# A change to a kernel

A Trainium2 kernel in Tile. Each change is traced through the code before it is run; then its result is given, and at the end why.

## The inputs

From the reference program:

~~~python
D_MODEL = 1024
BATCH = 1
SEQ = 1024
DEPTH = 1
D_MIX = D_MODEL
D_MLSTM = D_MIX // 2
N_MLSTM_HEADS = 4
MLSTM_HEAD_DIM = D_MLSTM // N_MLSTM_HEADS
D_NA = D_MIX - D_MLSTM
N_NA_HEADS = 8
NA_HEAD_DIM = D_NA // N_NA_HEADS
GRID_W = 64
WIN_H_MAX = 8
WIN_W = 16
CHUNK = 128
CONV_W = 3
N_GATE = 4 * N_MLSTM_HEADS
D_FF = 4 * D_MODEL
D_PLE = 256
RMS_EPS = 1e-6
SPLITS = (D_MLSTM, D_MLSTM, D_MLSTM, D_MLSTM, N_GATE, D_NA, D_NA, D_NA)
D_IN_PROJ = sum(SPLITS)
kernel_name = "hybrid_mlstm_natten_block"
_first_inputs = setup_inputs
_narrow_inputs = setup_inputs
~~~

The reference program's inputs, by name, type and shape:

~~~text
x: float32 [1, 1024, 1024]
p: float32 [1, 1, 1024, 256]
norm1_g: float32 [1, 1024]
w_in: float32 [1, 1024, 3600]
conv_w: float32 [1, 3, 1024]
conv_b: float32 [1, 1024]
gate_b: float32 [1, 16]
mlstm_norm_g: float32 [1, 4, 128]
q_norm_g: float32 [1, 8, 64]
k_norm_g: float32 [1, 8, 64]
rpb: float32 [1, 8, 15, 31]
w_out: float32 [1, 1024, 1024]
norm2_g: float32 [1, 1024]
w_ff1: float32 [1, 1024, 4096]
w_ff2: float32 [1, 4096, 1024]
ple_norm_g: float32 [1, 1024]
w_ple_gate: float32 [1, 1024, 1024]
w_ple_up: float32 [1, 256, 1024]
~~~

## The kernel

This version passes the check below. Parts that the changes do not touch are left out, as marked.

~~~python
from contextlib import ExitStack, contextmanager
import numpy as np
import concourse.bacc as _bacc
import concourse.bass as bass
import concourse.tile as tile
from concourse import mybir
from concourse._compat import with_exitstack
from concourse.bass_utils import run_bass_kernel_spmd
F32 = mybir.dt.float32
F32R = mybir.dt.float32r
AF = mybir.ActivationFunctionType
ALU = mybir.AluOpType
PSUM = bass.MemoryType.PSUM
DRAM = bass.MemoryType.DRAM
P = 128
T = 1024
D = 1024
KT = 8
NB0 = 3
LAG = 3
FINI = 2
NV1 = 2
PREP0 = (1, 3, 5)
PREPU = (1, 3, 5)
FILLU = ((1, 1, 1, 1, 1, 1, 0, 0), (0, 1, 0, 1, 0, 1, 0, 1), (1, 0, 1, 0, 1, 0, 1, 0), (1,) * 8)
TBC = (1, 2, 3, 4)
ORD = ('n0', 'm1', 'n1', 'm2', 'n2', 'm3', 'n3', 'm0')
GMC = (0, 2, 3, 4, 5)
FF = 4096
NEG = -1.0e30
EPS = 1e-6
KC0 = (0, 8, 24, 40)
KW = (24, 32, 32, 24)
V_G1, V_G2, V_G3, V_CW, V_CB, V_QG, V_KG, V_NG = 0, 8, 16, 24, 48, 56, 60, 64
NVEC = 68
C_ID, C_TF, C_TB, C_MF, C_MB, C_BLK, C_CM = 0, 128, 256, 384, 512, 640, 768
NCON = 768 + KW[0] + KW[1]
@with_exitstack
def tile_block(ctx, tc, xT, pT, w_in, w_out, w_ff1, w_ff2, w_gate, w_up, vecs, gate_b, rpbp, con,
               outT, dbg=None):
    nc = tc.nc
    dbg = dbg or {}
    V, S, G, TE = nc.vector, nc.scalar, nc.gpsimd, nc.tensor
    def dump(name, ap):
        if name in dbg:
            nc.sync.dma_start(dbg[name], ap)
    cp = ctx.enter_context(tc.tile_pool(name="cp", bufs=1))
    big = ctx.enter_context(tc.tile_pool(name="big", bufs=1))
    wp_ctx = tc.tile_pool(name="wp", bufs=2)
    wp = wp_ctx.__enter__()
    dr = ctx.enter_context(tc.tile_pool(name="dr", bufs=1, space=DRAM))
    pmm = ctx.enter_context(tc.tile_pool(name="pmm", bufs=3, space=PSUM))
    def utile(name):
        return big.tile([P, T], F32R, tag="u", bufs=16, name=name)
    def utile32(name):
        return big.tile([P, T], F32, tag="u", bufs=16, name=name)
    def htile(name, dt=F32):
        return big.tile([P, T], dt, tag="h", bufs=8, name=name)
    def mmps(name):
        return pmm.tile([P, 512], F32, tag="mm", name=name)
    vec = cp.tile([P, NVEC], F32, name="vec")
    x_raw = {}
    def vcol(off, j):
        return vec[:, off + j : off + j + 1]
    cn = cp.tile([P, NCON], F32, name="cn")
    ident = cn[:, C_ID : C_ID + P]
    blk = cn[:, C_BLK : C_BLK + P]
    ones = cp.tile([P, P], F32, name="ones")
    V.memset(ones, 1.0)
    warm = cp.tile([P, 1], F32, name="warm")
    S.activation(warm, ones[:, 0:1], AF.Copy)
    mhalf = cp.tile([P, 64], F32, name="mhalf")
    V.memset(mhalf, -0.5)
    qgs = cp.tile([P, 4], F32, name="qgs")
    Rb = cp.tile([P, T], F32, name="Rb")
    vd = dr.tile([T, 512], F32, name="vd")
    ogd = dr.tile([T, 512], F32, name="ogd")
    nvd = dr.tile([4, 64, 4, 4, P], F32, name="nvd")
    qnd = [dr.tile([P, T], F32, name=f"qnd{t}") for t in range(8)]
    upd = [dr.tile([P, T], F32, name=f"upd{e}") for e in range(8)]
    mqd = [dr.tile([P, T], F32, name=f"mqd{t}") for t in range(8)]
    zd = [dr.tile([P, FF // 256, T], F32, name=f"zd{i}") for i in range(3)]
    zd.append(dr.tile([P, FF // 256, 512], F32, name="zd3"))
    Md = dr.tile([P, P], F32, name="Md")
    rnd = [dr.tile([16, P], F32, name=f"rnd{t}") for t in range(8)]
    tabI = [dr.tile([P, 30 * KW[cb]], F32, name=f"tabI{cb}") for cb in range(2)]
    tabU = [dr.tile([P, 30 * KW[cb]], F32, name=f"tabU{cb}") for cb in range(2)]
    mark = {}
    @contextmanager
    def after(*names):
        with ExitStack() as st:
            for n in names:
                st.enter_context(tc.issue_after(mark[n]))
            yield
    def split(pool, raw, n, tag, name, bufs=None, act_hi=True, lo_eng=None, hl=None):
        hi, lo = hl or [pool.tile([P, n], F32R, tag=tag + x_, name=name + x_, bufs=bufs) for x_ in "hl"]
        if act_hi:
            mark["hi"] = S.activation(hi, raw, AF.Copy).ins
        else:
            V.tensor_copy(hi, raw)
        mark["lo"] = (lo_eng or V).tensor_tensor(lo, raw, hi.bitcast(F32), op=ALU.subtract).ins
        return hi, lo
    def load_w(src, kt, n, name, pool=None, tag="w", act_hi=True, inplace=False):
        pool = pool or wp
        raw = lo = pool.tile([P, kt * n], F32R if inplace else F32, tag=tag + "r", name=name + "r", bufs=3)
        if inplace:
            raw = lo.bitcast(F32)
        mark["ld"] = nc.sync.dma_start(raw.rearrange("p (k n) -> p k n", n=n), src).ins
        hl = (pool.tile([P, kt * n], F32R, tag=tag + "h", name=name + "h"), lo) if inplace else None
        hi, lo = split(pool, raw, kt * n, tag, name, act_hi=act_hi, hl=hl)
        v = lambda t: t.rearrange("p (k n) -> p k n", n=n)
        return v(hi), v(lo)
    def wview(w, k0, k1, c0, c1):
        return w[k0 * P : k1 * P, c0:c1].rearrange("(k p) n -> p k n", p=P)
    def passes(ahi, alo, bhi, blo):
        return ((ahi, bhi), (ahi, blo), (alo, bhi))
    def sumsq_to_rstd(acc, cols, name):
        n = len(cols)
        ps = mmps(name + "ps")
        for i in range(n):
            TE.matmul(ps[:, i : i + 1], acc[:, i * P : (i + 1) * P], ones[:, 0:1], start=True, stop=True)
        ms = cp.tile([P, KT], F32, tag="ms", name=name + "ms", bufs=2)
        mark["ms"] = V.tensor_scalar(ms[:, :n], ps[:, :n], 1.0 / D, EPS, op0=ALU.mult, op1=ALU.add).ins
        rs = cp.tile([P, KT], F32, tag="rs", name=name + "rs", bufs=2)
        mark["rs"] = G.tensor_tensor(rs[:, :n], ms[:, :n], mhalf[:, :n], op=ALU.pow).ins
        return rs
    def bcast_rstd(rs, cols, name, ps_=None):
        for i0 in range(0, len(cols), 4):
            pr = (ps_ or mmps)(f"{name}R{i0}")
            for i in range(i0, i0 + 4):
                TE.transpose(pr[:, (i - i0) * P : (i - i0 + 1) * P], rs[:, i : i + 1].broadcast_to([P, P]), ident)
            S.activation(Rb[:, cols[i0] * P : (cols[i0] + 4) * P], pr, AF.Copy)
    def sw_blocks(j, h1, h2, g1, g2, ta, tb, alloc, B, own, E_=None):
        def block(nm, src, g, E_=V):
            hi, lo = alloc(nm, j)
            if g is None:
                S.activation(hi, src, AF.Copy)
                E_.tensor_tensor(lo, src, hi.bitcast(F32), op=ALU.subtract)
            else:
                S.activation(hi, src, AF.Copy, scale=g)
                V.scalar_tensor_tensor(lo, src, g, hi.bitcast(F32), op0=ALU.mult, op1=ALU.subtract)
            B[nm, j] = hi, lo
        b11, b12, b21, b22 = h1[:, 0:512], h1[:, 512:], h2[:, 0:512], h2[:, 512:]
        d1, t3, t2, t4 = ta[:, 0:512], ta[:, 512:], tb[:, 0:512], tb[:, 512:]
# ... lines 145 to 147 left out
        S.activation(t3, b12, AF.Copy, scale=g1)
        V.scalar_tensor_tensor(t3, b22, g2, t3, op0=ALU.mult, op1=ALU.subtract)
        V.scalar_tensor_tensor(t2, b11, g1, t3, op0=ALU.mult, op1=ALU.add)
# ... lines 151 to 153 left out
        G.tensor_tensor(d1, b12, b11, op=ALU.subtract)
        block("t3", t3, None)
        block("t1", d1, g1)
        V.scalar_tensor_tensor(t4, b21, g2, t2, op0=ALU.mult, op1=ALU.subtract)
        block("t4", t4, None, E_ or V)
    def sw_prep(nm, srcs, s1, E_, mid=None):
        raw = []
        for f in range(2):
            r = wp.tile([P, T], F32, tag="wr", name=f"{nm}_{f}r", bufs=3)
            mark["ld"] = nc.sync.dma_start(r.rearrange("p (k n) -> p k n", n=P), srcs[f]).ins
            raw.append(r)
        a11, a12, a21, a22 = raw[0][:, 0:512], raw[0][:, 512:], raw[1][:, 0:512], raw[1][:, 512:]
        w = {}
        def put(t_, n, names, x_):
            hi, lo = split(wp, t_, n, "w", f"{nm}_{x_}")
            v = lambda y_: y_.rearrange("p (s k n) -> p s k n", k=4, n=P)
            for i, y_ in enumerate(names):
                w[y_] = v(hi)[:, i], v(lo)[:, i]
        put(raw[0], T, ("11", "12"), "a")
        E_.tensor_tensor(s1, a21, a22, op=ALU.add)
        E_.tensor_tensor(a21, a11, a21, op=ALU.subtract)
        E_.tensor_tensor(a11, s1, a11, op=ALU.subtract)
        E_.tensor_tensor(a12, a12, a11, op=ALU.subtract)
# ... lines 177 to 182 left out
        return w
    def sw_prods(nm, w, B, z, part, ps_):
        pss = {}
        def prod(an, bn, js=range(4)):
            ps = pss.get(an)
            if ps is None:
                ps = pss[an] = ps_(f"{nm}_{an}_{bn}")
            elif js[-1] == 3:
                js = (3,)
            for j in js:
                for i, (x_, y_) in enumerate(passes(w[an][0][:, j], w[an][1][:, j], *B[bn, j])):
                    TE.matmul(ps, x_, y_, start=j == 0 and i == 0, stop=j == 3 and i == 2)
            return ps
        def add(o, a, b):
            mark["add"] = V.tensor_tensor(o, a, b, op=ALU.add).ins
        c11, c12, c21, u2 = z[0][:, 0:512], z[0][:, 512:], z[1][:, 0:512], z[1][:, 512:]
# ... lines 199 to 213 left out
    def ps_mix(pool, tag):
        def ps_(name):
            nps[0] += 1
            return mmps(name) if nps[0] % 8 in (5, 6, 7) else pool.tile([P, 512], F32, tag=tag, name=name)
        return ps_
    uhi, ulo = [], []
    gates = cp.tile([P, KT, 16], F32, name="gates")
    gk = {n: cp.tile([P, 64], F32, name=n) for n in ("aa", "MP", "wpv", "wj", "enm")}
    pj_ctx = tc.tile_pool(name="pj", bufs=2)
    pj = pj_ctx.__enter__()
    gbb = pj.tile([P, 16], F32, name="gbb", bufs=1)
    m0p_ctx = tc.tile_pool(name="m0p", bufs=5, space=PSUM)
    m0p = m0p_ctx.__enter__()
    psq = ps_mix(m0p, "m0")
    def tok_proj(c0, nm, evac, steps=None, inplace=False):
        ws = []
        for k in (0, 4):
            ws.append(load_w(wview(w_in, k, k + 4, c0, c0 + 256), 4, 256, f"{nm}_{k}", inplace=inplace))
        return (steps or tok_steps)(ws, nm, evac)
    def tok_steps(ws, nm, evac):
        for j in range(KT):
            js = slice(j * P, (j + 1) * P)
            ps = mmps(f"{nm}p{j}")
            for k in range(KT):
                wh, wl = ws[k // 4]
                for i, (a, b) in enumerate(passes(uhi[k][:, js], ulo[k][:, js], wh[:, k % 4], wl[:, k % 4])):
                    mm = TE.matmul(ps[:, :256], a, b, start=k == 0 and i == 0, stop=k == KT - 1 and i == 2)
            mark["tk"] = mm.ins
            t_ = pj.tile([P, 256], F32, tag="B", name=f"{nm}t{j}", bufs=3)
            evac(t_, ps[:, :256], j)
            yield
    def tok_halves(ws, nm, evac):
        pss = [(mmps(f"{nm}p{j}") if j > 4 else m0p.tile([P, 512], F32, tag="m0", name=f"{nm}p{j}"))[:, :256] for j in range(KT)]
        for k in range(KT):
            wh, wl = ws[k // 4]
            for j in range(KT):
                js = slice(j * P, (j + 1) * P)
                ps = pss[j]
                for i, (a, b) in enumerate(passes(uhi[k][:, js], ulo[k][:, js], wh[:, k % 4], wl[:, k % 4])):
                    TE.matmul(ps, a, b, start=k == 0 and i == 0, stop=k == KT - 1 and i == 2)
                if k == KT - 1:
                    evac(pj.tile([P, 256], F32, tag="B", name=f"{nm}t{j}", bufs=3), ps, j)
            yield
    def proj_o(q, steps=None):
        cs = slice(q * 256, (q + 1) * 256)
        def evac(t_, ps, j):
            S.activation(t_, ps, AF.Copy, scale=rs1[:, j : j + 1])
            nc.sync.dma_start(ogd[j * P : (j + 1) * P, cs], t_)
        return tok_proj(1536 + q * 256, f"o{q}", evac, steps)
    def proj_nv(q, inplace=False):
        def evac(t_, ps, j):
            S.activation(t_, ps, AF.Copy, scale=rs1[:, j : j + 1])
            r = 2 * (j % 2)
            nc.sync.dma_start(nvd[r : r + 2, :, 2 * q : 2 * q + 2, j // 2].rearrange("r c p e -> (r c) p e"),
                              t_.rearrange("t (p e) -> t p e", e=P))
        return tok_proj(3088 + q * 256, f"nv{q}", evac, inplace=inplace)
    with tc.tile_pool(name="m0", bufs=2) as m0:
        acc = wp.tile([P, T], F32, tag="wl", name="acc")
        def g0_weights(interleave):
            hi = m0.tile([P, KT, 272], F32R, tag="tmh", name="g0h")
            lo = m0.tile([P, KT, 272], F32R, tag="tml", name="g0l")
            def put(ks, cs, raw):
                S.activation(hi[:, ks, cs], raw, AF.Copy)
                V.tensor_tensor(lo[:, ks, cs], raw, hi[:, ks, cs].bitcast(F32), op=ALU.subtract)
            for k in range(0, KT, 2):
                raw = wp.tile([P, 2, 256], F32, tag="wr", name=f"g0r{k}", bufs=3)
# ... lines 280 to 283 left out
                if k == 0:
                    raw = wp.tile([P, KT, 16], F32, tag="wr", name="g0rg", bufs=3)
# ... lines 286 to 288 left out
        def load_x(k):
            xr = wp.tile([P, T], F32, tag="wh", name=f"xr{k}")
# ... lines 291 to 296 left out
            else:
                sq = wp.tile([P, T], F32, tag="wl", name=f"sq{k}")
# ... lines 299 to 303 left out
        uph = m0.tile([P, 2, T], F32R, tag="tmh", name="uph")
        upl = m0.tile([P, 2, T], F32R, tag="tml", name="upl")
        for k in range(2):
            prw = wp.tile([P, T], F32, tag="wr", name=f"praw{k}", bufs=3)
            urw = htile("uraw1") if k else wp.tile([P, T], F32, tag="wr", name="uraw0", bufs=3)
            ph = m0.tile([P, T], F32R, tag="uph", name=f"p{k}h")
            pl = m0.tile([P, T], F32R, tag="upl", name=f"p{k}l")
# ... lines 311 to 319 left out
        ups = []
        for e in range(8):
            up = htile(f"up{e}")
            es = slice(e * P, (e + 1) * P)
            for hf in range(2):
                hs = slice(hf * 512, (hf + 1) * 512)
                ps = psq(f"up{e}_{hf}") if e < 4 else m0p.tile([P, 512], F32, tag="m0", name=f"up{e}_{hf}")
# ... lines 327 to 337 left out
        def g0_mm(ps, k, j):
            js = slice(j * P, (j + 1) * P)
            for i, (a, b) in enumerate(passes(uhi[k][:, js], ulo[k][:, js], g0w[0][:, k], g0w[1][:, k])):
                TE.matmul(ps[:, :272], a, b, start=k == 0 and i == 0, stop=k == KT - 1 and i == 2)
        def v_evac(q):
            def evac(t_, ps, j):
                mark["ev"] = S.activation(t_, ps, AF.Copy, scale=rs1[:, j : j + 1]).ins
                nc.sync.dma_start(vd[j * P : (j + 1) * P, q * 256 : (q + 1) * 256], t_)
            return evac
        pss = [m0p.tile([P, 512], F32, tag="m0", name=f"tmp0_{j}") for j in range(5)]
# ... lines 348 to 356 left out
        for j in range(8):
            v_evac(0)(pj.tile([P, 256], F32, tag="B", name=f"v0t{j}", bufs=3), pss[j][:, :256], j)
# ... lines 359 to 361 left out
    def run(it, n=None):
        for i, _ in enumerate(it):
            if n is not None and i == n - 1:
                return
    qk_m, na, B1 = {}, {}, {}
    with tc.tile_pool(name="pq", bufs=1) as pq:
        def t_alloc(nm, j):
            t_ = pq.tile([P, 2, 512], F32R, tag="b", bufs=16, name=f"u{nm}_{j}")
            return t_[:, 0], t_[:, 1]
        def t_blocks(j):
            xs = []
            for s in range(2):
                k = j + 4 * s
                xs.append(htile(f"x{k}"))
                nc.sync.dma_start(xs[s], xT[k * P : (k + 1) * P, :])
                for h_ in range(2):
                    hs = slice(h_ * 512, (h_ + 1) * 512)
                    B1[f"{s + 1}{h_ + 1}", j] = uhi[k][:, hs], ulo[k][:, hs]
            sw_blocks(j, xs[0], xs[1], vcol(V_G1, j), vcol(V_G1, j + 4), htile(f"ta{j}"), htile(f"tb{j}"), t_alloc, B1, False)
        def qk_prep(c):
            pr, na_ = int(ORD[c][1]), ORD[c][0] == "n"
            cols = [(2064 if na_ else 0) + 512 * i + pr * P for i in range(2)]
            s1 = pq.tile([P, 512], F32, tag="s1", name=f"s1q_{c}")
            return sw_prep(f"wq{c}", [wview(w_in, 0, 8, c0, c0 + P) for c0 in cols], s1, V if c == 0 else G)
        def finish_m(h, z, E_):
            for isk in range(2):
                t, r = 2 * h + isk, z[isk]
# ... lines 389 to 400 left out
                else:
                    qk_m[t] = y
        def finish_n(pr, z, E_):
            for isk in range(2):
                t, r = 2 * pr + isk, z[isk]
                E_.tensor_tensor(r, r, Rb, op=ALU.mult)
                nc.sync.dma_start(qnd[t], r)
                sq = htile(f"nsq{t}")
                S.activation(sq, r, AF.Square)
                na[t] = sq
        def na_ssq(t):
            sq = na[t]
            pss = mmps(f"ns{t}")
            for c in range(8):
                TE.matmul(pss[:, c:16:8], sq[:, c * P : (c + 1) * P], blk[:, 0:P:64], start=True, stop=True)
            ms = cp.tile([P, 16], F32, tag="nms", name=f"nms{t}", bufs=2)
            V.tensor_scalar(ms, pss[:, 0:16], 1.0 / 64, EPS, op0=ALU.mult, op1=ALU.add)
            G.tensor_tensor(ms, ms, mhalf[:, 0:16], op=ALU.pow)
            na[t] = ms
        def na_store(t):
            pst = mmps(f"nt{t}")
            TE.transpose(pst[:16, 0:P], na[t], ident)
            rT = pj.tile([P, 256], F32, tag="B", name=f"nrT{t}", bufs=3)[:16, :P]
            V.tensor_copy(rT, pst[:16, 0:P])
            nc.sync.dma_start(rnd[t], rT)
        def tables():
            for cb in range(2):
                kw = KW[cb]
                tu = pq.tile([P, 960], F32, tag="tu", name=f"tu{cb}", bufs=1)[:, : 30 * kw].rearrange("p (a s b) -> p a s b", s=2, b=kw)
# ... lines 430 to 446 left out
        def gate_math():
# ... lines 448 to 498 left out
            MP = gk["MP"]
# ... lines 500 to 512 left out
            MW = sc_[0:P, 896:1024]
# ... lines 514 to 529 left out
            MT_ = pj.tile([P, 256], F32, tag="B", name="MT_", bufs=3)[:, :P]
# ... lines 531 to 545 left out
        def finish_qk(c):
            (finish_m if ORD[c][0] == "m" else finish_n)(int(ORD[c][1]), zs.pop(c), G if c < 7 else V)
        tb = tables()
        def table_step(c):
            if c:
                with after("add", "ld"):
                    next(tb, None)
# ... lines 553 to 580 left out
    m1p_ctx = tc.tile_pool(name="m1p", bufs=1, space=PSUM)
    m1p = m1p_ctx.__enter__()
    with tc.tile_pool(name="m1", bufs=2) as m1:
        heads = {}
        def mlstm_front(h):
# ... lines 586 to 593 left out
            vh = m1.tile([P, 8, 130], F32, tag="vh", name=f"vh{h}")
# ... lines 595 to 597 left out
            for d_ in range(2):
                o = d_ * 32 + h * 8
                row = lambda r_: Md[r_ : r_ + 8, :].rearrange("c l -> (c l)")[None, :].broadcast_to([P, T])
                mb = m1.tile([P, 8, P], F32, tag="mb", name=f"mb{h}_{d_}", bufs=4)
                mbf = mb.rearrange("p c l -> p (c l)")
                nc.sync.dma_start(mbf, row(o))
                w = m1.tile([P, 8, P], F32, tag="qw", name=f"qw{h}_{d_}", bufs=4)
# ... lines 605 to 614 left out
        def mlstm_front2(h):
            y, vh, Es, qw, q, k = heads[h]
            cs = lambda c: slice(c * P, (c + 1) * P)
            kt = m1.tile([P, 8, P], F32, tag="kt", name=f"kt{h}")
            for g in range(2):
                pt = m1p.tile([P, 4, P], F32, tag="t", name=f"pt{h}_{g}")
# ... lines 621 to 623 left out
                pS = m1p.tile([P, 4, P], F32, tag="s", name=f"pS{h}_{g}")
# ... lines 625 to 630 left out
        def mlstm_sweeps(h):
            y, vh, Es, qw, kt = heads.pop(h)
            hh = m1.tile([P, 8, P], F32, tag="hh", name=f"hh{h}", bufs=2)
            ms = m1.tile([P, 8], F32, tag="hms", name=f"hms{h}")
            st = [None, None]
            seen = set()
            for i in range(8):
# ... lines 638 to 642 left out
                for d_ in range(2):
                    o = d_ * 32 + h * 8
                    c = 7 - i if d_ else i
                    C = st[d_]
                    col = slice(o + c, o + c + 1)
                    num = m1p.tile([P, 129], F32, tag="num", name=f"num{h}_{d_}_{c}", bufs=2)
# ... lines 649 to 651 left out
                    if i < 7:
                        wv = m1.tile([P, 129], F32, tag="wv", name=f"wv{h}_{d_}_{c}", bufs=3)
                        G.tensor_scalar(wv, vh[:, c, 0:129], wj[:, col], 1.0, op0=ALU.mult, op1=ALU.mult)
                        kv = m1p.tile([P, 129], F32, tag="kv", name=f"kv{h}_{d_}_{c}", bufs=1)
                        TE.matmul(kv, kt[:, c], wv, start=True, stop=True)
                        Cn = m1.tile([P, 129], F32, tag="C", name=f"C{h}_{d_}_{c}", bufs=4)
# ... lines 658 to 662 left out
                    den = m1.tile([P, 2], F32, tag="den", name=f"den{h}_{d_}_{c}", bufs=4)
# ... lines 664 to 669 left out
                    else:
                        V.scalar_tensor_tensor(hh[:, c], num[:, 0:P], den[:, 1:2], hh[:, c], op0=ALU.mult, op1=ALU.add)
                        sq = m1.tile([P, P], F32, tag="hsq", name=f"hsq{h}_{c}", bufs=2)
                        S.activation(sq, hh[:, c], AF.Square, accum_out=ms[:, c : c + 1])
            V.tensor_scalar(ms, ms, 1.0 / P, EPS, op0=ALU.mult, op1=ALU.add)
            rs = m1.tile([P, 8], F32, tag="hrs", name=f"hrs{h}")
            G.tensor_tensor(rs, ms, mhalf[:, 0:8], op=ALU.pow)
            heads[-1 - h] = y, rs, hh
        def mlstm_finish(h):
            y, rs, hh = heads.pop(-1 - h)
            ogs = m1.tile([P, 8, P], F32, tag="ogs", name=f"ogs{h}", bufs=1)
            nc.sync.dma_start(ogs, ogd[:, h * P : (h + 1) * P].rearrange("(c p) e -> p c e", p=P))
            S.activation(ogs, ogs, AF.Sigmoid)
            for g in range(2):
                pt = m1p.tile([P, 4, P], F32, tag="t", name=f"py{h}_{g}")
# ... lines 685 to 691 left out
        def unit_order(t_, rb):
            v = t_.rearrange("p (b r c i) -> p b c r i", b=2, r=8, c=4)[:, rb]
            return v[:, :, ::-1, ::-1]
        uo = lambda t_: t_.rearrange("p c (r i) -> p c r i", i=16)
        def natten_prep(pr, tl):
            kr, qr = (tl("raw", f"{x_}r{pr}") for x_ in "kq")
            def normed(t, raw):
                rb_ = tl("nrn", f"nr{t // 2}{t % 2}")
                nc.sync.dma_start(rb_, rnd[t].rearrange("(h c) l -> h (c l)", h=2)[:, None, :].broadcast_to([2, 64, T]))
                gcol = vcol(V_KG, pr) if t % 2 else qgs[:, pr : pr + 1]
                V.scalar_tensor_tensor(raw, raw, gcol, rb_, op0=ALU.mult, op1=ALU.mult)
# ... lines 703 to 705 left out
            hp = (slice(0, 64), slice(64, 128))
            def put(d_, src):
                nc.gpsimd.dma_start(d_, src)
            normed(2 * pr + 1, kr)
# ... lines 710 to 731 left out
        def m1tile(kind, name):
            dt = F32 if kind in ("raw", "nrn") else F32R
            if kind in ("kq", "kl", "nrn") or name[:2] == "kr":
                return htile(name, dt)
            t_ = wp.tile([P, T], dt, tag="wr", name=name, bufs=3)
            return [t_.rearrange("p (b c l) -> p b c l", b=2, l=P)[:, rb] for rb in range(2)] if kind == "ql" else t_
# ... lines 738 to 770 left out
    with tc.tile_pool(name="m2", bufs=2) as m2, tc.tile_pool(name="m2p", bufs=2, space=PSUM) as m2p:
        def load_vw(pr):
            vw = m2.tile([P, 4, 4, P], F32, tag="vw", name=f"vw{pr}")
            for cb in range(4):
                nc.sync.dma_start(vw[0 : 4 * KW[cb], cb], nvd[:, KC0[cb] : KC0[cb] + KW[cb], pr])
            return vw
        hres = {}
        CQ = (nc.sync, nc.sync)
        def natten_units(pr, hook):
# ... lines 780 to 783 left out
            for rb in range(2):
                pv = m2p.tile([P, 4, P], F32, tag="pv", name=f"pv{pr}_{rb}", bufs=1)
                for cb in range(4):
# ... lines 787 to 789 left out
                    tab = m2.tile([P, 12, 2, 32], F32, tag="tab", name=f"tab{pr}_{u}", bufs=3)
# ... lines 791 to 802 left out
                    for s in range(2):
                        hp = slice(64 * s, 64 * s + 64)
                        sc = m2p.tile([P, 12, kw], F32, tag="sc", name=f"sc{pr}_{u}_{s}")
# ... lines 806 to 808 left out
                        pc = m2.tile([P, 384], F32, tag="pc", name=f"pc{pr}_{u}_{s}", bufs=4)
                        pb = pc[:, :n]
                        st = m2.tile([P, 4], F32, tag="st", name=f"st{pr}_{u}_{s}", bufs=4)
# ... lines 812 to 816 left out
                        pt = m2p.tile([P, 3, P], F32, tag="pt", name=f"pt{pr}_{u}_{s}")
                        for j in range(3):
                            TE.transpose(pt[: 4 * kw, j], pb[:, j * 4 * kw : (j + 1) * 4 * kw], ident)
                        pT = m2.tile([P, 3, P], F32, tag="pT", name=f"pT{pr}_{u}_{s}", bufs=2)
# ... lines 821 to 836 left out
            dump(f"yb{pr}", ya.bitcast(F32))
        def out_part(e, half, ks, wh, wl, ps_):
            hs = slice(half * 512, (half + 1) * 512)
            ps = ps_(f"op{ks[0]}_{e}_{half}")
            for n, k in enumerate(ks):
                for i, (a, b) in enumerate(passes(wh[:, n], wl[:, n], yhi[k][:, hs], ylo[k][:, hs])):
                    TE.matmul(ps, a, b, start=n == 0 and i == 0, stop=n == len(ks) - 1 and i == 2)
            V.tensor_tensor(hres[e][:, hs], hres[e][:, hs], ps, op=ALU.add)
        def out_w(es, ks):
            return load_w(wview(w_out, ks[0], ks[-1] + 1, es[0] * P, (es[-1] + 1) * P), len(ks), len(es) * P, f"wo{ks[0]}_{es[0]}")
        def out_res(e):
            hres[e] = htile(f"h{e}")
            nc.sync.dma_start(hres[e], xT[e * P : (e + 1) * P, :])
        def out_proj(es, ks, ps_, w=None):
            for e in es:
                if e not in hres:
                    out_res(e)
            w = w or out_w(es, ks)
            for n, e in enumerate(es):
                for half in range(2):
                    out_part(e, half, ks, w[0][:, :, n * P : (n + 1) * P], w[1][:, :, n * P : (n + 1) * P], ps_)
                    yield
        def chain(*its):
            for it in its:
                yield from it
        def m2tile(kind, name):
            if kind == "ql":
                return [m2.tile([P, 4, P], F32R, tag="ql", name=f"{name}_{rb}", bufs=2) for rb in range(2)]
            pr = int(name[2])
            if kind == "kq" and pr in (1, 2):
                return (utile if pr == 1 else lambda n: htile(n, F32R))(name)
            return m2.tile([P, T], F32 if kind in ("raw", "nrn") else F32R, tag={"qh": "kh", "kl": "nrn"}.get(kind, kind), name=name, bufs={"raw": 2, "kq": 4}.get(kind, 1))
# ... lines 869 to 880 left out
            def hook(u):
                if pr < 3 and u in PREPU:
                    next(pre)
                    if u == PREPU[-1]:
                        vws[pr + 1] = load_vw(pr + 1)
                for _ in range(FILLU[pr][u]):
                    next(fills, None)
# ... lines 888 to 890 left out
    NC_ = FF // 256
    NB = 17
    ffp_ctx = tc.tile_pool(name="ffp", bufs=5, space=PSUM)
    ffp = ffp_ctx.__enter__()
    ps_ = ps_mix(ffp, "ff")
    with tc.tile_pool(name="ff1", bufs=1) as ff1:
        B = {}
        acc2 = utile32("acc2")
        sqs = []
        def sq_acc(acc, src):
            sqs.append(sqs[-2] if len(sqs) > 1 else utile32(f"sq2_{len(sqs)}"))
            S.activation(sqs[-1], src, AF.Square)
            G.tensor_tensor(acc, acc, sqs[-1], op=ALU.add)
        def b_alloc(nm, j):
            if len(B) < NB:
                t_ = ff1.tile([P, 2, 512], F32R, tag="b", bufs=NB, name=f"b{nm}_{j}")
            else:
                t_ = utile(f"b{nm}_{j}").rearrange("p (a b) -> p a b", a=2)
            return t_[:, 0], t_[:, 1]
        def blocks(j):
            h1, h2 = hres[j], hres[j + 4]
            tmp = utile32 if j > 1 else lambda n: wp.tile([P, T], F32, tag="wr", name=n, bufs=3)
            sw_blocks(j, h1, h2, vcol(V_G2, j), vcol(V_G2, j + 4), tmp(f"ta{j}_"), tmp(f"tb{j}_"), b_alloc, B, True, G if j < 3 else V)
        def squares(ks):
            for k in ks:
                if k == 0:
                    S.activation(acc2, hres[k], AF.Square)
                else:
                    sq_acc(acc2, hres[k])
        def prep(c, mid=None):
            s1 = ff1.tile([P, 512], F32, tag="s1", name=f"s1_{c}")
            return sw_prep(f"w1_{c}", [wview(w_ff1, 0, 8, (2 * c + f) * P, (2 * c + f + 1) * P) for f in range(2)],
                           s1, V if c < 2 else G, mid)
        def ff2_early(c):
            return zsplit(utile32(f"zr2_{c}"), utile(f"zh2_{c}"), utile(f"zl2_{c}"), zd[2][:, c]), w2_blocks(2, c)
        zt = {}
        PQ = nc.sync
        sk, dv = {}, []
        def w2raw(i, c, rows, e0, e1, pool, tag, bufs):
            raw = pool.tile([P, T], F32, tag=tag, name=f"w2r{i}_{c}", bufs=bufs)
            n = e1 - e0
            for s, f in enumerate(rows):
                nc.sync.dma_start(raw[:, s * n : (s + 1) * n], w_ff2[f * P : (f + 1) * P, e0:e1])
            return raw
        def w2_blocks(i, c):
            wr = wp, "wr", 3
            if i == 0:
# ... lines 938 to 946 left out
                hl = wp.tile([P, T], F32R, tag="wh", name=f"w2h0_{c}"), wp.tile([P, T], F32R, tag="wl", name=f"w2l0_{c}")
# ... lines 948 to 958 left out
            return split(wp, src, T, "w", f"w2_{i}_{c}")
        def zsplit(raw, hi, lo, src):
            nc.sync.dma_start(raw, src)
            S.activation(hi, raw, AF.Copy)
            dv.append(V.tensor_tensor(lo, raw, hi.bitcast(F32), op=ALU.subtract).ins)
            return hi, lo
        def products(c, w, part):
            if part != 1:
                zt[c] = utile32(f"z{c}_0"), utile32(f"z{c}_1")
            sw_prods(f"p{c}", w, B, zt[c], part, ps_)
        def finish(c):
            z = zt.pop(c)
            for z_ in z:
                V.scalar_tensor_tensor(z_, z_, 0.0, Rb, op0=ALU.max, op1=ALU.mult)
                S.activation(z_, z_, AF.Square)
            b11, b12, b21, b22 = z[0][:, 0:512], z[0][:, 512:], z[1][:, 0:512], z[1][:, 512:]
            tz = utile32(f"tz{c}")
            t3, t2 = tz[:, 0:512], tz[:, 512:]
            def put(i, s, src):
                (PQ if (i, s) in ((0, 1), (1, 1), (1, 0), (3, 0)) else nc.scalar).dma_start(zd[i][:, c, s * 512 : (s + 1) * 512], src)
            put(2, 1, b11)
            put(2, 0, b21)
            put(0, 0, b22)
            G.tensor_tensor(t3, b22, b12, op=ALU.subtract)
            G.tensor_tensor(t2, t3, b11, op=ALU.add)
            put(0, 1, t2)
            put(1, 1, t3)
            G.tensor_tensor(b12, b12, b11, op=ALU.subtract)
            put(1, 0, b12)
            G.tensor_tensor(b21, b21, t2, op=ALU.subtract)
            put(3, 0, b21)
        run(out_proj(range(4), (7,), ps_))
        w4, w5 = (out_w((e,), range(8)) for e in (4, 5))
        run(out_proj((4,), range(8), ps_, w4))
        blocks(0)
        run(out_proj((5,), range(8), ps_, w5))
        w4 = out_w((6, 7), range(4))
        w5 = out_w((6, 7), range(4, 8))
        run(out_proj((6, 7), range(4), ps_, w4))
        blocks(1)
        last = out_proj((6, 7), range(4, 8), ps_, w5)
        run(last, 2)
        squares((0, 4))
# ... lines 1002 to 1006 left out
        squares((2, 6))
        with after("hi"):
            squares((3, 7))
        for e in range(8):
            dump(f"h1_{e}", hres[e])
        for c in range(NC_):
            if c:
# ... lines 1014 to 1018 left out
            if c == 1:
                bcast_rstd(rs2, range(KT), "n2")
                finish(0)
            if c:
                products(c, w, 1)
            else:
                rs2 = sumsq_to_rstd(acc2, range(KT), "n2")
            if c + 1 < NC_:
                w = prep(c + 1)
# ... lines 1028 to 1031 left out
    with tc.tile_pool(name="ff2", bufs=2) as ff2:
        acc3, hg3 = {}, {}
        ADD = {"P1": ((0, 0), (0, 1), (1, 0), (1, 1)), "P2": ((0, 0),), "P3": ((0, 1),), "P4": ((1, 0),),
               "P5": ((0, 1), (1, 1)), "P6": ((0, 1), (1, 0), (1, 1)), "P7": ((1, 0), (1, 1))}
        def zload(i, c):
            t_ = [ff2.tile([P, T], dt, tag=x_, name=f"{x_}{i}_{c}") for x_, dt in (("zr", F32), ("zh", F32R), ("zl", F32R))]
            return zsplit(*t_, zd[i][:, 2 * c : 2 * c + 2].rearrange("p c t -> p (c t)") if i == 3 else zd[i][:, c])
        def step(i, c):
            with tc.issue_after(dv[-LAG]):
                return zload(i, c), w2_blocks(i, c)
        ev = []
        def ff2_sweep(i, nxt, names, ops, between, nadd):
            ps = {(n, e): ps_(f"f2_{n}_{e}") for n in names for e in range(4)}
            nst = NC_ // 2 if i == 3 else NC_
            for c in range(nst):
                (zh, zl), (wh, wl) = ops[c] if c < len(ops) else step(i, c)
                for s in range(2):
                    ss = slice(s * 512, (s + 1) * 512)
                    n = names[s % len(names)]
                    st, sp = c == 0 and (s == 0 or len(names) == 2), c == nst - 1 and (s == 1 or len(names) == 2)
                    for e in range(4):
                        es = slice(s * 512 + e * P, s * 512 + (e + 1) * P)
                        for k, (a, b) in enumerate(passes(wh[:, es], wl[:, es], zh[:, ss], zl[:, ss])):
                            pe_last = TE.matmul(ps[n, e], a, b, start=st and k == 0, stop=sp and k == 2)
                for _ in range(min(nadd, len(ev))):
                    add_h(*ev.pop(0))
                for f_, *a_ in between.get(c, ()):
                    f_(*a_)
            ops = [step(nxt, 0)] if nxt is not None else None
            for k, n in enumerate(names):
                for e in range(4):
                    src = ps[n, e]
                    if len(ADD[n]) > 1:
                        src = ff2.tile([P, 512], F32, tag=("gp", "up", "sq", "acc")[e], name=f"ev{n}_{e}")
                        S.activation(src, ps[n, e], AF.Copy)
                        ev.extend((t, r, e, src) for r, t in ADD[n])
                    else:
                        add_h(ADD[n][0][1], ADD[n][0][0], e, src)
            ev.sort(key=lambda a_: -a_[0])
            return ops, pe_last
        def add_h(t, r, e, src):
            o = hres[4 * r + e][:, t * 512 : (t + 1) * 512]
            V.tensor_tensor(o, o, src, op=ALU.add)
        def norm_half(hf, e0=0, e1=8):
            hs = slice(hf * 512, (hf + 1) * 512)
            if e0 == 0:
                acc3[hf] = ff2.tile([P, 512], F32, tag="acc", name=f"acc3_{hf}")
            for e in range(e0, e1):
                t_ = utile(f"hg3_{hf}_{e}").rearrange("p (a b) -> p a b", a=2)
                src, g = hres[e][:, hs], vcol(V_G3, e)
                S.activation(t_[:, 0], src, AF.Copy, scale=g)
                V.scalar_tensor_tensor(t_[:, 1], src, g, t_[:, 0].bitcast(F32), op0=ALU.mult, op1=ALU.subtract)
                hg3[hf, e] = t_
                if e == 0:
                    S.activation(acc3[hf], src, AF.Square)
                else:
                    sq = ff2.tile([P, 512], F32, tag="sq", name=f"sq3_{hf}_{e}")
                    S.activation(sq, src, AF.Square)
                    G.tensor_tensor(acc3[hf], acc3[hf], sq, op=ALU.add)
        gw = {}
        def gate_w(e):
            src, nm = wview(w_gate, 0, 8, e * P, (e + 1) * P), f"wg{e}"
            raw = wp.tile([P, T], F32, tag="wr", name=nm + "r", bufs=3)
            nc.sync.dma_start(raw.rearrange("p (k n) -> p k n", n=P), src)
            hl = split(wp, raw, T, "w", nm) if e < 2 else split(ff2, raw, T, "z", nm) if e < 4 else split(ff2, raw, T, "g", nm, bufs=4)
            gw[e] = [t_.rearrange("p (k n) -> p k n", n=P) for t_ in hl]
        def gate_mm(e, hf):
            ps = ps_(f"g{hf}_{e}")
            for k in range(KT):
                b = hg3[hf, k]
                for i, (x_, y_) in enumerate(passes(gw[e][0][:, k], gw[e][1][:, k], b[:, 0], b[:, 1])):
                    TE.matmul(ps, x_, y_, start=k == 0 and i == 0, stop=k == KT - 1 and i == 2)
            return ps
        def gate_evac(e, hf, ps):
            hs = slice(hf * 512, (hf + 1) * 512)
            up = ff2.tile([P, 512], F32, tag="up", name=f"up{hf}_{e}")
            nc.sync.dma_start(up, upd[e][:, hs])
            t_ = ff2.tile([P, 512], F32, tag="gp", name=f"gp{hf}_{e}")
            V.tensor_tensor(t_, ps, Rb[:, hs], op=ALU.mult)
            S.activation(t_, t_, AF.Sigmoid)
            V.tensor_tensor(t_, t_, up, op=ALU.mult)
            V.tensor_tensor(hres[e][:, hs], hres[e][:, hs], t_, op=ALU.add)
            nc.sync.dma_start(outT[e * P : (e + 1) * P, hs], hres[e][:, hs])
        GE = (4, 5, 6, 7, 2, 3, 0, 1)
        op, _ = ff2_sweep(2, 0, ("P2", "P1"), pre, {}, 0)
        op, _ = ff2_sweep(0, 1, ("P3", "P6"), op, {}, 2)
        op, _ = ff2_sweep(1, 3, ("P5", "P7"), op, {}, 1)
        between = {c: [] for c in range(8)}
        for n, e in enumerate(GE[:4]):
            between[NB0 + n] += [(norm_half, 1, 2 * n, 2 * n + 2), (gate_w, e)]
        _, pe_last = ff2_sweep(3, None, ("P4",), op, between, 4)
        for e in range(8):
            dump(f"h2_{e}", hres[e])
        for e in GE[4:]:
            gate_w(e)
        for hf in (1, 0):
            cols = range(hf * 4, hf * 4 + 4)
            rs3 = pending = None
            for n, e in enumerate(GE):
                with tc.issue_after(pe_last.ins):
                    ps = gate_mm(e, hf)
                if n == 0:
                    rs3 = sumsq_to_rstd(acc3[hf], cols, f"n3_{hf}")
                    pending = ps
                    continue
                if n == 1:
                    bcast_rstd(rs3, cols, f"n3_{hf}")
                    gate_evac(GE[0], hf, pending)
                    if hf == 1:
                        norm_half(0)
                gate_evac(e, hf, ps)
    ffp_ctx.__exit__(None, None, None)
    wp_ctx.__exit__(None, None, None)
def _constants():
    i = np.arange(P)
    c = np.zeros((P, NCON), np.float32)
    c[:, C_ID : C_ID + P] = np.eye(P)
    c[:, C_TF : C_TF + P] = i[:, None] <= i[None, :]
    c[:, C_TB : C_TB + P] = i[:, None] >= i[None, :]
    c[:, C_MF : C_MF + P] = np.where(i[:, None] <= i[None, :], 0.0, -NEG)
    c[:, C_MB : C_MB + P] = np.where(i[:, None] >= i[None, :], 0.0, -NEG)
    c[:, C_BLK : C_BLK + P] = i[:, None] // 64 == i[None, :] // 64
    o = C_CM
    for b in range(2):
        cb = np.where(i < 64, b, 3 - b)
        col = 16 * cb + 15 - i % 16
        start = np.clip(col - 8, 0, 48)[:, None]
        kc = np.array(KC0)[cb][:, None] + np.arange(KW[b])[None, :]
        c[:, o : o + KW[b]] = np.where((kc >= start) & (kc < start + 16), 0.0, NEG)
        o += KW[b]
    return c
def _pack(x, p, norm1_g, w_in, conv_w, conv_b, gate_b, mlstm_norm_g, q_norm_g, k_norm_g, rpb,
          w_out, norm2_g, w_ff1, w_ff2, ple_norm_g, w_ple_gate, w_ple_up):
    a = lambda t: np.asarray(t)
    cols = lambda t: a(t).reshape(-1, P).T
    vecs = np.concatenate(
        [cols(norm1_g), cols(norm2_g), cols(ple_norm_g),
         a(conv_w)[0].reshape(3, 8, P).transpose(2, 1, 0).reshape(P, 24),
         cols(conv_b), cols(q_norm_g), cols(k_norm_g), cols(mlstm_norm_g)], axis=1)
    C = np.ascontiguousarray
    return {
        "xT": C(a(x)[0].T), "pT": C(a(p)[0, 0].T), "w_in": C(a(w_in)[0]), "w_out": C(a(w_out)[0]),
        "w_ff1": C(a(w_ff1)[0]), "w_ff2": C(a(w_ff2)[0]), "w_gate": C(a(w_ple_gate)[0]),
        "w_up": C(a(w_ple_up)[0]), "vecs": C(vecs), "gate_b": C(a(gate_b).reshape(1, 16)),
        "rpbp": C(np.pad(a(rpb)[0], ((0, 0), (0, 0), (8, 8)))), "con": _constants(),
    }
def kernel(**inputs):
    arrays = _pack(**inputs)
    nc = _bacc.Bacc("TRN2", target_bir_lowering=False, num_devices=1)
    aps = [
        nc.dram_tensor(n, v.shape, mybir.dt.from_np(v.dtype), kind="ExternalInput").ap()
        for n, v in arrays.items()
    ]
    outT = nc.dram_tensor("outT", (D, T), F32, kind="ExternalOutput").ap()
    with tile.TileContext(nc) as tc:
        tile_block(tc, *aps, outT)
    r = run_bass_kernel_spmd(nc, [arrays], core_ids=[0])
    return np.ascontiguousarray(r.results[0]["outT"].T)[None]
~~~

## The check

Each version is built for the chip and then run in the instruction-level simulator with its race detector on. The run must end, and the outputs must be finite and agree with the reference within bounds. A version can fail by a data race, a semaphore race, a deadlock, NaN or inf, wrong values, a read of memory that it has not written, or a refusal by the build. The simulator fills memory that was never written with NaN and refuses most reads of bytes that still belong to an earlier tile. Tile gives a tile its slot at its first write; tiles of one tag take their slots in the order in which the code first writes them, while other ready work may be reordered; a deadlock over slots is found when the kernel is built.

## Change 1, to the kernel above

~~~diff
--- before.py
+++ after.py
@@ -20,8 +20,8 @@
 LAG = 3
 FINI = 2
 NV1 = 2
-PREP0 = (1, 3, 5)
-PREPU = (1, 3, 5)
+PREP0 = (0, 1, 2)
+PREPU = (1, 2, 4)
 FILLU = ((1, 1, 1, 1, 1, 1, 0, 0), (0, 1, 0, 1, 0, 1, 0, 1), (1, 0, 1, 0, 1, 0, 1, 0), (1,) * 8)
 TBC = (1, 2, 3, 4)
 ORD = ('n0', 'm1', 'n1', 'm2', 'n2', 'm3', 'n3', 'm0')
@@ -1030,7 +1030,7 @@
             if c:
                 finish(c)
     with tc.tile_pool(name="ff2", bufs=2) as ff2:
-        acc3, hg3 = {}, {}
+        acc3 = {}
         ADD = {"P1": ((0, 0), (0, 1), (1, 0), (1, 1)), "P2": ((0, 0),), "P3": ((0, 1),), "P4": ((1, 0),),
                "P5": ((0, 1), (1, 1)), "P6": ((0, 1), (1, 0), (1, 1)), "P7": ((1, 0), (1, 1))}
         def zload(i, c):
@@ -1072,74 +1072,142 @@
         def add_h(t, r, e, src):
             o = hres[4 * r + e][:, t * 512 : (t + 1) * 512]
             V.tensor_tensor(o, o, src, op=ALU.add)
-        def norm_half(hf, e0=0, e1=8):
-            hs = slice(hf * 512, (hf + 1) * 512)
-            if e0 == 0:
-                acc3[hf] = ff2.tile([P, 512], F32, tag="acc", name=f"acc3_{hf}")
-            for e in range(e0, e1):
-                t_ = utile(f"hg3_{hf}_{e}").rearrange("p (a b) -> p a b", a=2)
-                src, g = hres[e][:, hs], vcol(V_G3, e)
-                S.activation(t_[:, 0], src, AF.Copy, scale=g)
-                V.scalar_tensor_tensor(t_[:, 1], src, g, t_[:, 0].bitcast(F32), op0=ALU.mult, op1=ALU.subtract)
-                hg3[hf, e] = t_
-                if e == 0:
-                    S.activation(acc3[hf], src, AF.Square)
-                else:
-                    sq = ff2.tile([P, 512], F32, tag="sq", name=f"sq3_{hf}_{e}")
-                    S.activation(sq, src, AF.Square)
-                    G.tensor_tensor(acc3[hf], acc3[hf], sq, op=ALU.add)
-        gw = {}
-        def gate_w(e):
-            src, nm = wview(w_gate, 0, 8, e * P, (e + 1) * P), f"wg{e}"
-            raw = wp.tile([P, T], F32, tag="wr", name=nm + "r", bufs=3)
-            nc.sync.dma_start(raw.rearrange("p (k n) -> p k n", n=P), src)
-            hl = split(wp, raw, T, "w", nm) if e < 2 else split(ff2, raw, T, "z", nm) if e < 4 else split(ff2, raw, T, "g", nm, bufs=4)
-            gw[e] = [t_.rearrange("p (k n) -> p k n", n=P) for t_ in hl]
-        def gate_mm(e, hf):
-            ps = ps_(f"g{hf}_{e}")
-            for k in range(KT):
-                b = hg3[hf, k]
-                for i, (x_, y_) in enumerate(passes(gw[e][0][:, k], gw[e][1][:, k], b[:, 0], b[:, 1])):
-                    TE.matmul(ps, x_, y_, start=k == 0 and i == 0, stop=k == KT - 1 and i == 2)
+        GB, t2s = {}, {}
+        half = lambda r, t, j: hres[4 * r + j][:, t * 512 : (t + 1) * 512]
+        def f512(tag, name):
+            return ff2.tile([P, 512], F32, tag=tag, name=name)
+        def g_block(nm, j, tile_, src, g, E_):
+            t_ = tile_(f"g{nm}_{j}").rearrange("p (a b) -> p a b", a=2)
+            hi, lo = t_[:, 0], t_[:, 1]
+            if g is None:
+                S.activation(hi, src, AF.Copy)
+                E_.tensor_tensor(lo, src, hi.bitcast(F32), op=ALU.subtract)
+            else:
+                S.activation(hi, src, AF.Copy, scale=g)
+                V.scalar_tensor_tensor(lo, src, g, hi.bitcast(F32), op0=ALU.mult, op1=ALU.subtract)
+            GB[nm, j] = hi, lo
+        def f2tile(tag, bufs=2):
+            return lambda n: ff2.tile([P, T], F32R, tag=tag, name=n, bufs=bufs)
+        def sumsq3(r, t, j):
+            if t not in acc3:
+                acc3[t] = f512("acc", f"acc3_{t}")
+                S.activation(acc3[t], half(r, t, j), AF.Square)
+            else:
+                sq = f512("up", f"sq3_{t}_{r}_{j}")
+                S.activation(sq, half(r, t, j), AF.Square)
+                G.tensor_tensor(acc3[t], acc3[t], sq, op=ALU.add)
+        def g_pre(j):
+            g1, g2 = vcol(V_G3, j), vcol(V_G3, j + 4)
+            b11, b12, b22 = half(0, 0, j), half(0, 1, j), half(1, 1, j)
+            t2 = t2s[j] = f512("gp" if j < 2 else "sq", f"gt2_{j}")
+            t3, d1 = f512("up", f"gt3_{j}"), f512("up", f"gd1_{j}")
+            g_block("11", j, utile, b11, g1, V)
+            S.activation(t3, b12, AF.Copy, scale=g1)
+            V.scalar_tensor_tensor(t3, b22, g2, t3, op0=ALU.mult, op1=ALU.subtract)
+            V.scalar_tensor_tensor(t2, b11, g1, t3, op0=ALU.mult, op1=ALU.add)
+            G.tensor_tensor(d1, b12, b11, op=ALU.subtract)
+            g_block("t2", j, utile, t2, None, G)
+            g_block("22", j, utile, b22, g2, V)
+            g_block("t3", j, utile, t3, None, V)
+            g_block("t1", j, f2tile("gh", 4), d1, g1, V)
+        def g_post(j):
+            g2, b21 = vcol(V_G3, j + 4), half(1, 0, j)
+            t2 = t2s.pop(j)
+            g_block("21", j, f2tile("zr" if j % 2 else "zh"), b21, g2, V)
+            V.scalar_tensor_tensor(t2, b21, g2, t2, op0=ALU.mult, op1=ALU.subtract)
+            g_block("t4", j, f2tile("gl", 4), t2, None, V)
+        def g_prep(c):
+            raw = []
+            for f in range(2):
+                r = wp.tile([P, T], F32, tag="wr", name=f"wg{c}_{f}r", bufs=3)
+                nc.sync.dma_start(r.rearrange("p (k n) -> p k n", n=P), wview(w_gate, 0, 8, (2 * c + f) * P, (2 * c + f + 1) * P))
+                raw.append(r)
+            a11, a12, a21, a22 = raw[0][:, 0:512], raw[0][:, 512:], raw[1][:, 0:512], raw[1][:, 512:]
+            s1 = wp.tile([P, T], F32, tag="wr", name=f"wg{c}s", bufs=3)[:, 0:512]
+            w = {}
+            def put(x_, *parts):
+                hi, lo = (wp.tile([P, T], F32R, tag="w" + y_, name=f"wg{c}{x_}{y_}") for y_ in "hl")
+                for i, (nm, src, fn) in enumerate(parts):
+                    h_, l_ = hi[:, i * 512 : i * 512 + 512], lo[:, i * 512 : i * 512 + 512]
+                    fn()
+                    S.activation(h_, src, AF.Copy)
+                    V.tensor_tensor(l_, src, h_.bitcast(F32), op=ALU.subtract)
+                    w[nm] = [y_.rearrange("p (k n) -> p k n", n=P) for y_ in (h_, l_)]
+            sub = lambda o, x_, y_: lambda: G.tensor_tensor(o, x_, y_, op=ALU.subtract)
+            nop = lambda: None
+            def s23():
+                G.tensor_tensor(s1, a21, a22, op=ALU.add)
+                sub(a21, a11, a21)()
+                sub(a11, s1, a11)()
+            put("a", ("11", a11, nop), ("s2", a11, s23))
+            put("b", ("s4", a11, sub(a11, a12, a11)), ("s3", a21, nop))
+            put("c", ("s1", s1, nop), ("12", a12, nop))
+            put("d", ("22", a22, nop))
+            return w
+        def g_prod(c, w, an, bn):
+            ps = ps_(f"g{c}_{an}")
+            for j in range(4):
+                for i, (x_, y_) in enumerate(passes(w[an][0][:, j], w[an][1][:, j], *GB[bn, j])):
+                    TE.matmul(ps, x_, y_, start=j == 0 and i == 0, stop=j == 3 and i == 2)
             return ps
-        def gate_evac(e, hf, ps):
-            hs = slice(hf * 512, (hf + 1) * 512)
-            up = ff2.tile([P, 512], F32, tag="up", name=f"up{hf}_{e}")
-            nc.sync.dma_start(up, upd[e][:, hs])
-            t_ = ff2.tile([P, 512], F32, tag="gp", name=f"gp{hf}_{e}")
-            V.tensor_tensor(t_, ps, Rb[:, hs], op=ALU.mult)
-            S.activation(t_, t_, AF.Sigmoid)
-            V.tensor_tensor(t_, t_, up, op=ALU.mult)
-            V.tensor_tensor(hres[e][:, hs], hres[e][:, hs], t_, op=ALU.add)
+        zg = {}
+        def g_first(c, w):
+            c11, c12, u2, c22 = zg[c] = [f512(t_, f"z{t_}{c}") for t_ in ("gp", "up", "sq", "acc")]
+            add = lambda o, x_, y_: V.tensor_tensor(o, x_, y_, op=ALU.add)
+            p1 = g_prod(c, w, "11", "11")
+            S.activation(c11, p1, AF.Copy)
+            S.activation(u2, p1, AF.Copy)
+            add(u2, u2, g_prod(c, w, "s2", "t2"))
+            add(c12, u2, g_prod(c, w, "s4", "22"))
+            add(u2, u2, g_prod(c, w, "s3", "t3"))
+            p5 = g_prod(c, w, "s1", "t1")
+            add(c12, c12, p5)
+            add(c22, u2, p5)
+        def g_last(c, w, ups):
+            c11, c12, u2, c22 = zg.pop(c)
+            g_evac(c12, 2 * c, 1, ups)
+            g_evac(c22, 2 * c + 1, 1, ups)
+            V.tensor_tensor(c11, c11, g_prod(c, w, "12", "21"), op=ALU.add)
+            g_evac(c11, 2 * c, 0, ups)
+            V.tensor_tensor(u2, u2, g_prod(c, w, "22", "t4"), op=ALU.add)
+            g_evac(u2, 2 * c + 1, 0, ups)
+        def g_evac(z, e, t, ups):
+            hs = slice(t * 512, (t + 1) * 512)
+            E_ = V if e > 5 or t == 0 else G
+            V.tensor_tensor(z, z, Rb[:, hs], op=ALU.mult)
+            S.activation(z, z, AF.Sigmoid)
+            E_.tensor_tensor(z, z, ups[e % 2][:, hs], op=ALU.mult)
+            E_.tensor_tensor(hres[e][:, hs], hres[e][:, hs], z, op=ALU.add)
             nc.sync.dma_start(outT[e * P : (e + 1) * P, hs], hres[e][:, hs])
-        GE = (4, 5, 6, 7, 2, 3, 0, 1)
         op, _ = ff2_sweep(2, 0, ("P2", "P1"), pre, {}, 0)
         op, _ = ff2_sweep(0, 1, ("P3", "P6"), op, {}, 2)
         op, _ = ff2_sweep(1, 3, ("P5", "P7"), op, {}, 1)
         between = {c: [] for c in range(8)}
-        for n, e in enumerate(GE[:4]):
-            between[NB0 + n] += [(norm_half, 1, 2 * n, 2 * n + 2), (gate_w, e)]
+        for n in range(4):
+            between[NB0 + n] += [(g_pre, n)] + [(sumsq3, r, t, n) for r, t in ((0, 1), (1, 1), (0, 0))]
         _, pe_last = ff2_sweep(3, None, ("P4",), op, between, 4)
         for e in range(8):
             dump(f"h2_{e}", hres[e])
-        for e in GE[4:]:
-            gate_w(e)
-        for hf in (1, 0):
-            cols = range(hf * 4, hf * 4 + 4)
-            rs3 = pending = None
-            for n, e in enumerate(GE):
+        w = g_prep(0)
+        for c in range(4):
+            if c == 0:
                 with tc.issue_after(pe_last.ins):
-                    ps = gate_mm(e, hf)
-                if n == 0:
-                    rs3 = sumsq_to_rstd(acc3[hf], cols, f"n3_{hf}")
-                    pending = ps
-                    continue
-                if n == 1:
-                    bcast_rstd(rs3, cols, f"n3_{hf}")
-                    gate_evac(GE[0], hf, pending)
-                    if hf == 1:
-                        norm_half(0)
-                gate_evac(e, hf, ps)
+                    g_first(c, w)
+                for j in range(4):
+                    g_post(j)
+                    sumsq3(1, 0, j)
+                for t in (1, 0):
+                    cols = range(t * 4, t * 4 + 4)
+                    bcast_rstd(sumsq_to_rstd(acc3[t], cols, f"n3_{t}"), cols, f"n3_{t}")
+            else:
+                g_first(c, w)
+            ups = []
+            for e in (2 * c, 2 * c + 1):
+                ups.append(ff2.tile([P, T], F32, tag="zl", name=f"upg{e}"))
+                nc.sync.dma_start(ups[-1], upd[e])
+            g_last(c, w, ups)
+            if c < 3:
+                w = g_prep(c + 1)
     ffp_ctx.__exit__(None, None, None)
     wp_ctx.__exit__(None, None, None)
 def _constants():
~~~

### Trace

1. Hunks in order:
   - `PREP0` and `PREPU` move the points where natten preparation is advanced (tags `h`, `u`, `wr`, `raw`, `kq`, `kh`, `nrn`, `ql`).
   - `hg3` is dropped.
   - `norm_half`, `gate_w`, `gate_mm` and `gate_evac` go. In their place come `g_block`, `sumsq3`, `g_pre`, `g_post`, `g_prep`, `g_prod`, `g_first`, `g_last` and `g_evac`, which are a Winograd form of the gate product. They touch ff2 tags `gp up sq acc gh gl zr zh zl`, wp tags `wr wh wl`, tag `u`, and PSUM tags `ff` and `mm`.
   - `between[3..6]` now calls `g_pre` and three `sumsq3`. The tail loops over c = 0..3.

2. Does the algebra give the gate product? `raw[0]` holds output block 2c with k = 0..3, then k = 4..7. So a11, a12, a21, a22 pair with `half(r, t, j)` = `hres[4r+j]`, column half t.
   - In `g_prep`: s1 = a21+a22; a21 becomes a11-a21 (S3); a11 becomes s1-a11 (S2). Later `sub(a11, a12, a11)` gives S4 = a12-S2. "11" is split before `s23` overwrites a11, and S2 is split before S4 overwrites it. a12 and a22 are never overwritten.
   - In `g_pre`: t3 = g2·b22 - g1·b12; t2 = g1·b11 + t3; d1 = b12-b11, scaled by g1. In `g_post`: t2 becomes g2·b21 - T2, which is minus T4.
   - Sums: c12 = P11 + S2T2 + S4B22 + S1T1. u2 = P11 + S2T2 + S3T3. c22 = u2 + S1T1. c11 = P11 + A12B21. The last, u2 + A22·(B21-T2), is C21. All four are right, and `g_evac` sends them to (2c,1), (2c+1,1), (2c,0) and (2c+1,0), which match.

3. Are the `hres` halves final when read? Sweep 1 leaves P5 and P7: 8 tiles with two targets each, 16 entries. Sweep 3 pops 4 per trip, so c = 0, 1, 2, 3 empty the list before `between[3]` runs. Earlier lists held 16 entries (popped 2 × 16 times) and 12 (popped 1 × 16). P4 changes only (r, t) = (1, 0), while `g_pre` reads (0,0), (0,1) and (1,1). `g_post` and `sumsq3(1, 0, j)` come after the sweep has added P4, so every read sees finished values.

4. Sum of squares: t = 1 receives (0,1,n) and (1,1,n) for n = 0..3. t = 0 receives (0,0,n), then (1,0,j). That is eight blocks each. The first write is an `AF.Square` into `acc3[t]`, so no unwritten bytes are added. The rstd calls come later in the code.

5. Tag `u`: `g_pre` takes 11, t2, 22, t3 for four j, 16 tiles in 16 slots, as many as `hg3` used. The early `zr2`, `zh2`, `zl2` tiles are spent in sweep 2. Tags `gh` and `gl` take four [P,T] tiles with bufs=4. The old `split(ff2, raw, T, "g", nm, bufs=4)` took the same sizes. `zr` and `zh` take 21 for j = 1, 3 and j = 0, 2, two each in two slots. `zl` takes two `upg` tiles per c. Space does not grow.

6. Can `g_first(0)` deadlock? It precedes `g_post` in code.
   - c11 has tag `gp`, whose two slots hold `gt2_0` and `gt2_1`. u2 has tag `sq`, whose two hold `gt2_2` and `gt2_3`. These leave only after `g_post` reads them.
   - `g_post(j)` needs b21, a `zh` or `zr` slot and a `gl` slot. It needs nothing from `g_first` and takes no `gp`, `sq`, `up` or PSUM tile. Being ready, it can be placed ahead of the waiting copies, so c11 and u2 then receive slots.

7. c22 has tag `acc`, and both slots are held by `acc3_1` and `acc3_0`. `acc3_1` is complete after `between[6]` and is released by the ones-matmuls of `sumsq_to_rstd(acc3[1])`, which need one `mm` bank.
   - In the worst phase of `nps`, three of the five products sit in `mm`, namely S4, S3 and S1. Those of S4 and S3 are freed once u2 and c12 are written, needing only `g_post`. Just S1's `p5` waits for c22, so at most one of three `mm` banks is stuck and the statistic gets one. The chain ends there.

8. Tag `up` must keep code order: c12, then the four `sq3_0_1_j`. c12 needs u2 and the S4 product, and u2 needs `g_post(2)`. No `g_post` waits on `sumsq3(1, 0, ...)`, so nothing closes a loop. While c12 holds one slot, the squares pass through the other. Even if they had to wait for c12, its `g_evac` needs `Rb` of t = 1 and the `upg0` tile, and neither depends on `acc3_0`.

9. In `between`, `g_pre` holds t3 and d1 in `up` together. Their readers are S, V and G splits that take no further `up` tile, and the squares follow after them. The `ev` tiles of `gp`, `up`, `sq`, `acc` were consumed by trip 3. P4 needs no such tile, since `len(ADD["P4"])` is 1.

10. Weights: `put` a, b, c, d take four `wh`/`wl` pairs in two slots.
    - Tile c waits for products 11 and s2, d for s4 and s3; both pairs come from `g_first`, whose matmuls run a, a, b, b, then c (s1).
    - So c's only early reader comes after a is free. Tile d and the "12" half of c are read in `g_last`.
    - The three `wr` tiles (raw0, raw1, s1) stay until c and d are split. `g_prep(c + 1)` comes after `g_last(c)`. Tile d writes only columns 0:512, and only "22" is read from it.

11. PSUM groups: `g_prod` starts at j = 0, i = 0 and stops at j = 3, i = 2, one bank tile per product, 12 matmuls. The PSUM page of the Trainium skill says the first matmul of a group clears the bits of its bank, so separate banks keep groups apart. Each V add of a product in `g_first` and `g_last` has one PSUM input, the other being SBUF. G reads only SBUF in `s23`, `d1`, the t2 low part and `g_evac`, which respects the rule that GpSimd cannot reach PSUM.

12. `g_evac` overwrites `hres` halves after the gate operands were copied into `GB`; `g_post` and the last squares precede it in code and the tiles are tracked. `Rb` is written for t = 1, then t = 0, before `g_last(0)`. `upd[e]` is a DRAM tile filled earlier, read whole and sliced by `hs`. The output store covers all eight e and both t. Each F32R operand is written as F32R by S, V or G.

13. `PREPU = (1, 2, 4)` keeps three advances, and `load_vw(pr + 1)` still follows at `PREPU[-1]`. Sources in DRAM (`rnd`, `qnd`, `nvd`) come from earlier code. Could an earlier request block? A prep waiting for a slot held by the current pair does not stop later units that are ready. `PREP0`'s use and `natten_prep`'s stages are partly left out, so the `h` slots there cannot be counted.

14. Accuracy: the gate now carries sums of blocks, but still in three split passes with fp32 accumulation, the scheme the ff products already use. The result passes a sigmoid, so the growth in rounding error should stay small.

15. Weighing: no fault is found. The riskiest new access is the first write of c22 in `g_first(0)`, which needs the slot of `acc3_1`. The line that closes it is `bcast_rstd(sumsq_to_rstd(acc3[t], cols, ...)...)` with t = 1 first, whose inputs do not depend on c22. What remains is slot order around the unprinted natten stages. The forecast is a pass, with a build-time slot deadlock as the main alternative.

Verdict before the run: it passes the check (chance of passing: 77 in 100).

### Result

The version passed the check.

## Why change 1 passed

A near version deadlocked:

~~~text
DeadlockException: Deadlock detected!
Tile gt4_3_11542 (needed by I-11543, InstActivation from kernel.py::1083) is waiting for a slot of tag 'gl' of pool 'ff2' (bufs=4); all of that tag's slots are held by gt4_0_11512, gt4_1_11522, gt4_2_11532, t2s2_11262.
Tile wg2ah_11794 (needed by I-11796, InstActivation from kernel.py::1135) is waiting for a slot of tag 'wh' of pool 'wp' (bufs=2); all of that tag's slots are held by wg0dh_11428, wg1dh_11657.
Tile wg3_0r_11948 (needed by I-11949, InstDMACopy from kernel.py::1125) is waiting for a slot of tag 'wr' of pool 'wp' (bufs=3); all of that tag's slots are held by wg2_0r_11789, wg2_1r_11791, wg2s_11793.
[cut]
~~~

From that version to this one:

~~~diff
--- before.py
+++ after.py
@@ -1100,8 +1100,6 @@
             g1, g2 = vcol(V_G3, j), vcol(V_G3, j + 4)
             b11, b12, b22 = half(0, 0, j), half(0, 1, j), half(1, 1, j)
-            if j % 2 == 0:
-                t2s[j // 2] = ff2.tile([P, T], F32, tag="gl", name=f"t2s{j}", bufs=4)
-            t2 = t2s[j // 2][:, j % 2 * 512 : j % 2 * 512 + 512]
-            t3, d1 = f512("gp", f"gt3_{j}"), f512("gp", f"gd1_{j}")
+            t2 = t2s[j] = f512("gp" if j < 2 else "sq", f"gt2_{j}")
+            t3, d1 = f512("up", f"gt3_{j}"), f512("up", f"gd1_{j}")
             g_block("11", j, utile, b11, g1, V)
             S.activation(t3, b12, AF.Copy, scale=g1)
@@ -1115,5 +1113,5 @@
         def g_post(j):
             g2, b21 = vcol(V_G3, j + 4), half(1, 0, j)
-            t2 = t2s[j // 2][:, j % 2 * 512 : j % 2 * 512 + 512]
+            t2 = t2s.pop(j)
             g_block("21", j, f2tile("zr" if j % 2 else "zh"), b21, g2, V)
             V.scalar_tensor_tensor(t2, b21, g2, t2, op0=ALU.mult, op1=ALU.subtract)
~~~

The easiest place to break is `g_post(j)`: `g_block("t4", j, f2tile("gl", 4), t2, None, V)` writes a new `gl` tile while reading `t2`. The four t4 tiles live until the last `g_prod(c, w, "22", "t4")`, at c = 3, so they need all four `gl` slots. The line that keeps this right is `t2 = t2s[j] = f512("gp" if j < 2 else "sq", f"gt2_{j}")`, which leaves `gl` to t4 alone. Each t2 tile then frees its `gp` or `sq` slot once its own `g_post` has read it, and c11 and u2 of `g_first(0)` can follow.

The near version put two t2 tiles in `gl` as well: six tiles in four slots. The first pair tile is freed after j = 1, so gt4_2 gets a slot. The second, `t2s2_11262`, is still the source of t4 at j = 3. The message shows that state: gt4_3 waits while gt4_0, gt4_1, gt4_2 and `t2s2_11262` hold the tag. Its own write would have to precede the release of the tile it reads. The waits on `wh` and `wr` are likely downstream: the product with "22" of `wg0dh_11428` needs t4 of all four j.

The deciding rule is a slot at first write, as the stated check says, and release after the last access, read or write (here the last reader), which the message fits.

The trace in hindsight. The forecast was right. Steps 5 and 6 decided it together: step 5 counts four `gl` tiles against bufs=4, and step 6 shows `g_post` taking no `gp`, `sq`, `up` or PSUM tile, so c11 and u2 can wait for it. Steps 7, 8 and 10 close the `acc`, `up` and weight-slot chains. One detail of step 9 is wrong: no G split reads t3 or d1. G writes d1 and takes the low part of t2, while S and V read t3 and d1; the step's conclusion stands. The pass settles that the slot order builds, that the new `PREP0` and `PREPU` build, and that step 14's accuracy estimate holds within the check's bounds. Step 13 rested on left-out lines of `natten_prep`, and step 14 was an estimate. Behaviour on a chip: not run.

To carry over. When a change parks a short-lived source in the same tag as the long-lived tiles split from it, count both against `bufs` at the last split: the source still holds its slot while the last destination asks for one.
